# A change to a kernel

A Trainium2 kernel in Tile. Each change is traced through the code before it is run; then its result is given, and at the end why.

## The inputs

From the reference program:

~~~python
D_MODEL = 1024
BATCH = 1
SEQ = 512
DEPTH = 1
CHUNK = 64
Q_BLOCK = 128
EPS = 1e-6
D_MIX = D_MODEL
M_HEADS = 4
M_WIDTH = D_MIX // 2
M_HEAD_DIM = M_WIDTH // M_HEADS
CONV_WIDTH = 4
A_HEADS = 4
A_WIDTH = D_MIX - M_WIDTH
A_HEAD_DIM = A_WIDTH // A_HEADS
A_QK_DIM = A_HEAD_DIM // 2
IN_SIZES = (2 * M_WIDTH, M_WIDTH, M_WIDTH, M_HEADS, M_HEADS, A_WIDTH, A_WIDTH, A_WIDTH)
IN_COLS = sum(IN_SIZES)
IN_SPLITS = tuple(int(s) for s in np.cumsum(IN_SIZES)[:-1])
N_GROUPS = 4
EXPERTS_PER_GROUP = 8
N_EXPERTS = N_GROUPS * EXPERTS_PER_GROUP
TOP_K = 2
D_EXPERT = D_MODEL // 2
MOE_BLOCK = 256
GRID_W = 64
CTX_LEN = 256
D_HYENA = 512
D_GLA = D_MODEL - D_HYENA
GLA_HEADS = 4
GLA_DK = D_GLA // 2
GLA_DV = D_GLA
GLA_HEAD_DK = GLA_DK // GLA_HEADS
GLA_HEAD_DV = GLA_DV // GLA_HEADS
GATE_RANK = 16
GATE_NORMALIZER = 16.0
GLA_CHUNK = 64
SHORT_CONV = 3
FILTER_EMB = 33
FILTER_BANDS = (FILTER_EMB - 1) // 2
FILTER_HIDDEN = 64
FAST_DECAY_PCT = 0.3
SLOW_DECAY_PCT = 1.5
def setup_inputs(seed=0):
    out = dict(first_inputs(seed))
    for name, value in second_inputs(seed + 1).items():
        if name != "x":
            out[name + "_2"] = value
    return out
def setup_inputs(seed=0):
    import zlib
    import numpy as np
    out = dict(_drawn_inputs(seed))
    spreads = {}
    factors = {'b_igate': 64.0,
     'conv_b': 4.113,
     'm_norm_w': 3.022,
     'q_norm_w': 5.212,
     'k_norm_w': 4.299,
     'lambda_q1': 4.993,
     'a_norm_w': 3.586,
     'norm2_w': 3.468,
     'b_group': 5.609,
     'b_expert': 4.018,
     'ctx_2': 5.178,
     'c_ctx_2': 6.718,
     'norm_mlp_2': 20.085,
     'conv_b_2': 20.797,
     'gk_w_fwd_2': 3.276,
     'gk_b_fwd_2': 8.0,
     'gk_w_bwd_2': 3.329,
     'gk_b_bwd_2': 8.0,
     'gla_norm_2': 54.879,
     'norm_mix_2': 2.826,
     'filt_b1_2': 8.0,
     'filt_b2_2': 4.702,
     'filt_b3_2': 4.83,
     'filt_freq_2': 8.0}
    for name, (base, spread) in spreads.items():
        noise = np.random.default_rng([zlib.crc32(name.encode()), seed]).standard_normal(out[name].shape)
        drawn = base * np.exp(spread * noise) if base else spread * noise
        out[name] = __import__('jax').numpy.asarray(drawn.astype(out[name].dtype))
    for name, factor in factors.items():
        out[name] = (out[name] * factor).astype(out[name].dtype)
    return out
~~~

## The kernel

This version passes the check below. Parts that the changes do not touch are left out, as marked.

~~~python
import contextlib
import itertools
import math
import numpy as np
import concourse.bass as bass
import concourse.tile as tile
from concourse import mybir
from concourse.bass import ds
F32 = mybir.dt.float32
F32R = mybir.dt.float32r
BF = mybir.dt.bfloat16
I32 = mybir.dt.int32
AF = mybir.ActivationFunctionType
OP = mybir.AluOpType
# ... lines 15 to 17 left out
NST, DBL, MID, NMAX = 34, 4, 24, 15
SPEC = 13
ORDER = "uuutssgududssududu"
LAST = "uuutssuddddssuuuu"
# ... lines 22 to 31 left out
def rsqrt(g, pool, ss, n, scale, tag):
    *steps, y = rsqrt_steps(g, pool, ss, n, scale, tag)
    for f in steps:
        f()
    return y
def rsqrt_steps(g, pool, ss, n, scale, tag):
# ... lines 38 to 42 left out
    def last():
        g.last = nc.vector.scalar_tensor_tensor(y, t, 1.5, y, op0=OP.add, op1=OP.mult).ins
# ... lines 45 to 51 left out
def roots(g, v, tts):
    V = g.nc.vector
    s1, a, y, t = ([v[:, tt, i:i + 1] for tt in tts] for i in range(1, 5))
# ... lines 55 to 60 left out
    for _ in range(3):
# ... lines 62 to 65 left out
def split_psum(g, hi, lo, ps, scale=None):
# ... lines 67 to 69 left out
        nc.vector.tensor_tensor(lo, ps, hi, op=OP.subtract)
    else:
        nc.scalar.activation(hi, ps, AF.Copy, scale=scale)
        nc.vector.scalar_tensor_tensor(lo, ps, scale, hi, op0=OP.mult, op1=OP.subtract)
def ring(g, kind, shape, dt):
    if kind == "raw" and g.once and g.turn[kind] == g.once[0][0]:
        return g.once.pop(0)[1]
    pools = g.rings[kind]
    pool, tag, bufs = pools[g.turn[kind] % len(pools)]
    g.turn[kind] += 1
    if pool is not g.resid:
        return pool.tile(shape, dt, name=tag, tag=tag, bufs=bufs)
    if bufs == 0:
        g.xraw = pool.tile([128, 2, 2, 512], F32, name="xr", tag=tag, bufs=1)
    return g.xraw[:, bufs]
def xtile(g, shape, name, dt=F32R):
    g.turn_x += 1
    return g.moe.tile(shape, dt, name=name, tag=f"xg{g.turn_x % 3}", bufs=1)
def set_rings(g, extra=(), base=True):
    g.rings = {"raw": [(g.wst, "wraw", g.nraw)] * g.nraw if base else [], "hi": [(g.wst, "whi", g.nhl)], "lo": [(g.wst, "wlo", g.nhl)]}
    g.turn = dict.fromkeys(g.rings, 0)
    for pool, tag, nr, nh in extra:
        g.rings["raw"] += [(pool, tag + "r", nr)] * nr
        if nh:
            g.rings["hi"].append((pool, tag + "h", nh))
            g.rings["lo"].append((pool, tag + "l", nh))
def wload(g, w, k0, nk, c0, ncol):
    raw = ring(g, "raw", [128, 2, 512], F32)
    g.nc.sync.dma_start(raw[:, :nk, :ncol], w[k0:k0 + nk * 128, c0:c0 + ncol].rearrange("(a p) c -> p a c", p=128))
    return raw
def wchunk(g, w, k0, nk, c0, ncol, raw=None, to=None):
    nc = g.nc
    if raw is None:
        raw = wload(g, w, k0, nk, c0, ncol)
# ... lines 104 to 111 left out
    g.nc.tensor.matmul(ps, ah, bh, start=start, stop=False)
    g.nc.tensor.matmul(ps, al, bh, start=False, stop=False)
    g.nc.tensor.matmul(ps, ah, bl, start=False, stop=stop)
def dense_nat(g, xh, xl, w, c0, ncol, evac, nkt=8, kt0=0, ntt=4, tail=0, pre=None, to=None):
# ... lines 116 to 125 left out
        for tt in range(ntt):
# ... lines 127 to 129 left out
    if tail:
        last = [wchunk(g, w, (kt0 + c) * 128, 2, c0, ncol, to=to and [t[:, c - end:c - end + 2, :] for t in to])
                for c in range(end, nkt, 2)]
        for tt in range(ntt):
            for i, (hi, lo) in enumerate(last):
                part(tt, end + 2 * i, hi, lo)
            evac(tt, acc[tt][:, :ncol])
def dense_tr(g, xh, xl, w, c0, ntile, evac, nkt=8, M=128, N=512, first=False):
    acc = [g.ps.tile([128, 512], F32, name="acc", tag="acc", bufs=4) for _ in range(ntile)]
# ... lines 139 to 143 left out
    if first:
        begin = 4
        hl = [wchunk(g, w, c * 128, 2, c0, ntile * M) for c in (0, 2)]
        for n in (slice(0, N // 2), slice(N // 2, N)):
            for c in (0, 2):
                for j in range(ntile):
                    part(j, c, *hl[c // 2], n)
# ... lines 151 to 160 left out
def setup(g):
# ... lines 162 to 169 left out
    g.identf = g.const.tile([128, 128], F32, name="identf")
# ... lines 171 to 173 left out
class Rows:
    def __init__(self, g, name, n):
        self.t = [g.resid.tile([128, 2, n], F32, name=name + i, tag="x" + i, bufs=1) for i in "ab"]
    def __getitem__(self, i):
        return self.t[i[1] // 2][i[0], i[1] % 2, i[2]]
def load_x(g, src):
    g.x = Rows(g, "x", 1024)
    for tt in range(4):
        g.nc.sync.dma_start(g.x[:, tt, :], src[tt * 128:tt * 128 + 128, :])
def mixer1(g, mp):
    nc, A = g.nc, g.A
    xh = g.ahl.tile([128, 8, 512], F32R, name="xh", tag="ahi", bufs=1)
    xl = g.ahl.tile([128, 8, 512], F32R, name="xl", tag="alo", bufs=1)
    w_in = A["w_in"][0]
    def big(name, slot=None):
        return mp.tile([128, 4 * 516], F32, name=name, tag="n8" + (slot or name), bufs=1)
    xT = [big(f"xT{i}", sl)[:, :2048].rearrange("p (a b) -> p a b", a=4) for i, sl in enumerate(("av", "o"))]
    pre = []
    for c in range(0, 8, 2):
        nc.sync.dma_start(xT[c // 4][:, c % 4:c % 4 + 2, :], A["l_xT"][:, c:c + 2, :])
        pre.append(wload(g, w_in, c * 128, 2, 2056, 512))
    load_x(g, A["x"][0])
    x = g.x
    nc.sync.dma_start(g.identf, A["c_ident"])
    def front():
        for c in range(0, 8, 2):
            for kt in (c, c + 1):
                t, sc = xT[kt // 4][:, kt % 4, :], col(g, "norm1_w", kt)
                nc.scalar.activation(xh[:, kt, :], t, AF.Copy, scale=sc)
                nc.vector.scalar_tensor_tensor(xl[:, kt, :], t, sc, xh[:, kt, :], op0=OP.mult, op1=OP.subtract)
# ... lines 204 to 206 left out
    def row_scale():
        ss = mp.tile([128, 4], F32, name="ss1")
        for tt in range(4):
            scr = mp.tile([128, 1024], F32, name="scr4", tag="p", bufs=4)
            if tt % 2:
                nc.vector.scalar_tensor_tensor(scr, x[:, tt, :], 1.0, x[:, tt, :], op0=OP.mult, op1=OP.mult,
                                               accum_out=ss[:, tt:tt + 1])
            else:
                nc.scalar.activation(scr, x[:, tt, :], AF.Square, accum_out=ss[:, tt:tt + 1])
        g.r1 = rsqrt(g, mp, ss, 4, 1.0 / 1024, "r1")
    def row_scale_row(r1):
        pr = g.ps.tile([128, 512], F32, name="pr", tag="t", bufs=4)
        for tt in range(4):
            dg = mp.tile([128, 128], F32, name="dg", tag="dg", bufs=2)
            nc.vector.tensor_scalar(dg, g.identf, r1[:, tt:tt + 1], None, op0=OP.mult)
# ... lines 222 to 231 left out
    def side():
        mod_setup(g)
        yield
    side = side()
    def step():
        next(side, None)
    g.side = front()
    fill(g)
    dense_nat(g, xh, xl, w_in, 2056, 512, nat(aq), pre=pre)
    g.side = ada(g, mp, range(4), 4, "ada")
# ... lines 242 to 259 left out
    for d in range(2):
        c = slice(32 * d, 32 * d + 4)
        nc.vector.tensor_copy(ghi[:, :, c], graw[:, :, d, :])
        nc.vector.tensor_tensor(glo[:, :, c], graw[:, :, d, :], ghi[:, :, c], op=OP.subtract)
    pg = g.ps.tile([128, 512], F32, name="pg", tag="t", bufs=4)
    for kt in range(8):
        mm3(g, pg[:36, :], ghi[:, kt, :], glo[:, kt, :], xh[:, kt, :], xl[:, kt, :], kt == 0, kt == 7)
    step()
    dense_nat(g, xh, xl, w_in, 3080, 512, nat(av))
    step()
    gates = mlstm_gates(g, mp, pg, gb, rb)
    o = big("o")[:, :2048].rearrange("p (a b) -> p a b", a=4)
    step()
# ... lines 273 to 282 stand in the diff
        nc.gpsimd.memset(dst[:, :, 0:4], 0.0)
        def f(j, ps):
            ch = base + j
            u = dst[:, j, :]
            nc.vector.tensor_tensor(u[:, 4:516], ps, rb, op=OP.mult)
            cv = mp.tile([128, 512], F32, name="cv", tag="cv", bufs=2)
            nc.scalar.activation(cv, u[:, 1:513], AF.Identity, scale=col(g, "conv_w", ch), bias=col(g, "conv_b", ch))
            for k in range(1, 4):
                nc.vector.scalar_tensor_tensor(cv, u[:, k + 1:k + 513], col(g, "conv_w", k * 8 + ch), cv, op0=OP.mult, op1=OP.add)
            th = mp.tile([128, 512], F32, name="th", tag="cu", bufs=2)
            nc.scalar.activation(th, cv, AF.Tanh, scale=0.5)
            nc.vector.scalar_tensor_tensor(u[:, 4:516], th, 1.0, cv, op0=OP.add, op1=OP.mult)
        return f
# ... lines 296 to 303 left out
    def evo(tt, ps):
        nr = g.r1h
        nc.scalar.activation(mo[:, tt, :], ps, AF.Tanh, scale=nr[:, tt:tt + 1])
# ... lines 307 to 311 left out
    yh = g.ahl.tile([128, 8, 512], F32R, name="yh", tag="ahi", bufs=1)
    yl = g.ahl.tile([128, 8, 512], F32R, name="yl", tag="alo", bufs=1)
    for src, kt0, nm in ((o, 4, "a_norm_w"), (hm, 0, "m_norm_w")):
        if nm == "a_norm_w":
            sc = mp.tile([128, 1], F32, name="anw")
            nc.vector.tensor_scalar(sc, col(g, nm), 1.0 - LAMBDA_INIT, None, op0=OP.mult)
        else:
            sc = col(g, nm)
        for h in range(4):
            pt = g.ps.tile([128, 512], F32, name="pt", tag="acc" if kt0 else "t", bufs=4)
            for tt in range(4):
                nc.tensor.transpose(pt[:, tt * 128:tt * 128 + 128], src[:, tt, h * 128:h * 128 + 128], g.identf)
            split_psum(g, yh[:, kt0 + h, :], yl[:, kt0 + h, :], pt, sc)
# ... lines 325 to 328 left out
def add_w_out(g, yh, yl, kt0):
    nc = g.nc
    w_out = g.A["w_out"][0]
    for dh in range(2):
        def add(tt, ps, dh=dh):
            xs = g.x[:, tt, dh * 512:dh * 512 + 512]
            nc.vector.tensor_tensor(xs, ps, xs, op=OP.add)
            if kt0 == 0 and dh == 1:
                nc.gpsimd.dma_start(g.xs[tt * 128:tt * 128 + 128, :], g.x[:, tt, :])
        dense_nat(g, yh, yl, w_out, dh * 512, 512, add, nkt=4, kt0=kt0, tail=2 * (kt0 == 0 and dh == 1))
def group_rms(g, mp, src, n, D, scale, tag, big):
    nc = g.nc
    sq = big("sq")[:, :2048].rearrange("p (a b) -> p a b", a=4)
    nc.scalar.activation(sq, src, AF.Square)
    ss = mp.tile([128, n], F32, name=tag + "s", tag=tag + "s")
    nc.vector.tensor_reduce(ss, sq.rearrange("p a (b c) -> p (a b) c", c=D), axis=AX.X, op=OP.add)
    r = rsqrt(g, mp, ss, n, scale, tag)
    v = src.rearrange("p a (b c) -> p (a b) c", c=D)
    nc.vector.tensor_tensor(v, v, r[:, :, None].to_broadcast([128, n, D]), op=OP.mult)
def attention(g, mp, aq, ak, av, o, big):
    nc, A = g.nc, g.A
    lv = mp.tile([128, 4, 64], F32, name="lv", tag="graw", bufs=1)
    nc.scalar.dma_start(lv.rearrange("p a b -> p (a b)"), A["l_lambda"].to_broadcast([128, 256]))
    ld = mp.tile([128, 4], F32, name="ld")
    for i in range(2):
        nc.vector.scalar_tensor_tensor(lv[:, 2 * i, :], lv[:, 2 * i, :], 1.0, lv[:, 2 * i + 1, :], op0=OP.mult,
                                       op1=OP.mult, accum_out=ld[:, i:i + 1])
# ... lines 356 to 367 left out
    qz = big("qz", "sq")[:, :2048].rearrange("p (i c t) -> p i c t", i=2, c=2)
    nc.gpsimd.memset(qz, 0.0)
    for h in range(4):
        hs = slice(h * 128, h * 128 + 128)
        pq = g.ps.tile([128, 512], F32, name="pq", tag="t", bufs=4)
        for tt in range(4):
            nc.tensor.transpose(pq[:, tt * 128:tt * 128 + 128], aq[:, tt, hs], g.identf)
# ... lines 375 to 379 left out
        for tt in range(4):
            nc.tensor.transpose(pk[:, tt * 128:tt * 128 + 128], ak[:, tt, hs], g.identf)
        kT = mp.tile([128, 512], F32, name="kT", tag="kT", bufs=2)
        nc.vector.tensor_scalar(kT, pk, col(g, "k_norm_w"), None, op0=OP.mult)
        for qt in range(4):
# ... lines 385 to 387 left out
            for c in range(2):
# ... lines 389 to 392 left out
                nc.scalar.activation(p[:, c, :n], s[:, :n], AF.Exp, bias=st[:, c:c + 1], accum_out=st[:, 2 + c:3 + c])
# ... lines 394 to 398 left out
            for kb in range(qt + 1):
                nc.tensor.transpose(pa[:, kb * 128:kb * 128 + 128], p[:, 0, kb * 128:kb * 128 + 128], g.identf)
            at = mp.tile([128, 512], F32, name="at", tag="at", bufs=2)
# ... lines 402 to 407 left out
def mlstm_gates(g, mp, pg, gb, rb):
# ... lines 409 to 417 left out
    nc.scalar.activation(sp, sp, AF.Exp, scale=-1.0)
# ... lines 419 to 421 left out
    one = g.ones[0:4, 0:1].to_broadcast([4, 512])
    nc.vector.tensor_tensor_scan(B, one, lf, 0.0, op0=OP.mult, op1=OP.add)
    nc.vector.tensor_tensor(ig, ig, B, op=OP.subtract)
    M = lf
# ... lines 426 to 432 left out
    for tt in range(4):
# ... lines 434 to 441 left out
def mlstm(g, mp, gates, mq, mk, v1, mo, hm, big):
    nc, A = g.nc, g.A
    ac, em, Mh, Ml = gates
    for h in range(4):
# ... lines 446 to 452 left out
        for s in range(4):
            t0 = s * 128
# ... lines 455 to 461 left out
        for tt in range(4):
# ... lines 463 to 475 left out
def routing_setup(g):
# ... lines 477 to 487 left out
    g.iota = p.tile([128, 256], F32, name="iota")
    nc.gpsimd.iota(g.iota, pattern=[[1, 256]], base=0, channel_multiplier=0, allow_small_or_imprecise_dtypes=True)
    g.jm = g.gap.tile([128, 8], F32, name="jm")
    nc.vector.tensor_scalar(g.jm, g.iota[:, 0:8], -16.0, None, op0=OP.add)
    g.before = g.gap.tile([128, 128], BF, name="before")
# ... lines 493 to 495 left out
def routing_rows(g):
    nc, x, tp = g.nc, g.x, g.gap
    ss = tp.tile([128, 4], F32, name="ss2")
# ... lines 499 to 501 left out
    hl = g.ahl.tile([128, 4, 1024], F32R, name="hl", tag="alo", bufs=1)
    for tt in range(4):
# ... lines 504 to 512 left out
    for tt in range(4):
        if tt == 3:
            scales(3, 1)
        for i in range(2):
            pt = g.ps.tile([128, 512], F32, name="pt", tag="t", bufs=4)
# ... lines 518 to 528 left out
    for t in range(4):
        if t == 3:
            h.append(g.gap1.tile([128, 1024], F32, name="h", tag="y", bufs=2))
# ... lines 532 to 535 left out
    for t0, n in ((0, 3), (3, 1)):
        nc.vector.tensor_tensor(lg[:, t0:t0 + n], pl[t0 // 3][:, t0 * 36:(t0 + n) * 36].rearrange("p (a b) -> p a b", b=36),
                                r2[:, t0:t0 + n, None].to_broadcast([128, n, 36]), op=OP.mult)
    g.hh, g.hl, g.lg = hh, hl, lg
def routing(g, first):
    nc, tp, p, lg = g.nc, g.gap, g.moe, g.lg
    nc.vector.tensor_tensor(lg, lg, g.bge[:, None, :].to_broadcast([128, 4, 36]), op=OP.add)
    def new(shape, name, dt=F32):
        return tp.tile(shape, dt, name=name)
# ... lines 545 to 548 left out
    V = nc.vector
    gl = lg[:, :, 0:4]
    gm = new([128, 4], "gm")
    V.tensor_reduce(gm, gl, axis=AX.X, op=OP.max)
    gd = new([128, 4, 4], "gd")
    V.tensor_tensor(gd, gl, bc(gm, 4), op=OP.subtract)
    gc = new([128, 4, 4], "gc")
    V.scalar_tensor_tensor(gc, gd, 0.0, jm(4), op0=OP.is_equal, op1=OP.mult)
    gi = new([128, 4], "gi")
    V.tensor_reduce(gi, gc, axis=AX.X, op=OP.min)
    go = new([128, 4, 4], "go")
    V.tensor_tensor(go, jm(4), bc(gi, 4), op=OP.is_equal)
# ... lines 561 to 565 left out
    V.tensor_reduce(m1, ei, axis=AX.X, op=OP.max)
    V.tensor_tensor(ei, ei, bc(m1, 8), op=OP.subtract)
    c8 = new([128, 4, 8], "c8")
    V.scalar_tensor_tensor(c8, ei, 0.0, jm(8), op0=OP.is_equal, op1=OP.mult)
# ... lines 570 to 575 left out
    V.tensor_reduce(m2, ei, axis=AX.X, op=OP.max)
    V.tensor_tensor(ei, ei, bc(m2, 8), op=OP.subtract)
    V.scalar_tensor_tensor(c8, ei, 0.0, jm(8), op0=OP.is_equal, op1=OP.mult)
# ... lines 579 to 582 left out
    V.scalar_tensor_tensor(v1, ik, 64.0, v1, op0=OP.mult, op1=OP.add)
# ... lines 584 to 590 left out
    for tt in range(4):
# ... lines 592 to 594 left out
    for tt in range(4):
        nc.tensor.matmul(pc[:, 128:160], g.ones_b, both[:, tt, :], start=tt == 0, stop=tt == 3)
    t0 = tp.tile([128, 2, 128], F32, name="t0", tag="t0", bufs=1)
# ... lines 598 to 602 left out
    V.tensor_scalar(g.slot0, rk, 63.5, 8192.0, op0=OP.is_ge, op1=OP.mult)
    V.tensor_tensor(v1, v1, rk, op=OP.add)
    V.tensor_tensor(g.slot0, g.slot0, v1, op=OP.add)
# ... lines 606 to 612 left out
    V.scalar_tensor_tensor(d, cm, 2.5, d, op0=OP.is_le, op1=OP.mult)
    V.tensor_scalar(cm, cm, 2.0, None, op0=OP.min)
    V.tensor_tensor(rank, g.iota[:, 0:32], cm, op=OP.subtract)
    V.tensor_scalar(pos, rank, MID - 0.5, cm[:, 31:32], op0=OP.is_ge, op1=OP.mult)
    V.tensor_tensor(pos, pos, rank, op=OP.add)
    V.scalar_tensor_tensor(rank, cm, MID - 1.0, pos, op0=OP.add, op1=OP.subtract)
    V.tensor_tensor(rank, rank, d, op=OP.mult)
    V.tensor_tensor(pos, pos, rank, op=OP.add)
    sc = new([128, 2, 32], "sc")
    V.tensor_scalar(rank, pos, -float(MID), 0.0, op0=OP.add, op1=OP.max)
    V.tensor_scalar(rank, rank, 2.0, 64.0, op0=OP.min, op1=OP.mult)
# ... lines 624 to 629 left out
    V.tensor_reduce(vc, t1, axis=AX.X, op=OP.add)
# ... lines 631 to 636 left out
    V.tensor_tensor(le, pos[0:1, None, :].to_broadcast([1, 32, 32]), g.iota[0:1, 0:32, None].to_broadcast([1, 32, 32]), op=OP.is_equal)
    nc.gpsimd.tensor_tensor(le, le, g.iota[0:1, None, 0:32].to_broadcast([1, 32, 32]), op=OP.mult)
    eo = new([1, 64], "eo")
    V.tensor_reduce(eo[:, 32:64], le, axis=AX.X, op=OP.add)
    g.eoi = p.tile([1, 64], I32, name="eoi")
    V.tensor_copy(g.eoi[:, 32:64], eo[:, 32:64])
# ... lines 643 to 649 left out
    V.tensor_scalar(ov[:, 2], ov[:, 2], 64.0, 64.0 * NST, op0=OP.mult, op1=OP.add)
    V.tensor_tensor(ov[:, 2], ov[:, 2], sc[:, 0], op=OP.subtract)
    V.tensor_tensor(ov[:, 2], ov[:, 2], sc[:, 1], op=OP.subtract)
    t1 = t1[:, 0]
    v2 = new([128, 8], "v2")
    V.tensor_tensor(t1, oh8, ov[:, 2][:, None, :].to_broadcast([128, 8, 32]), op=OP.mult)
    V.tensor_reduce(v2, t1, axis=AX.X, op=OP.add)
    V.tensor_tensor(v2, v2, vc[:, 1], op=OP.mult)
    g.slot = p.tile([128, 2, 4], F32, name="slot")
    V.tensor_tensor(g.slot.rearrange("p k a -> p (k a)"), vc[:, 0], v2, op=OP.add)
    le = g.yg.tile([1, 16, 32], F32, name="le", tag="G", bufs=1)
    V.tensor_tensor(le, ov[0:1, 1][:, None, :].to_broadcast([1, 16, 32]), g.iota[0:1, 0:16, None].to_broadcast([1, 16, 32]), op=OP.is_le)
# ... lines 662 to 664 left out
    V.tensor_copy(g.eoi[:, 0:17], eo[:, 0:17])
    wt = tp.tile([128, 28], F32, name="wt", tag="t0", bufs=1)
    gx, gs, e2, t2 = wt[:, 0:16].rearrange("p (a b) -> p a b", a=4), wt[:, 16:20], wt[:, 20:24], wt[:, 24:28]
    nc.scalar.activation(gx, gd, AF.Exp)
    nc.scalar.activation(e2, m2, AF.Exp)
    V.tensor_reduce(gs, gx, axis=AX.X, op=OP.add)
    V.reciprocal(gs, gs)
    g.wk = g.b2c.tile([128, 2, 4], F32, name="wk")
    V.tensor_scalar(t2, e2, 1.0, None, op0=OP.add)
    V.reciprocal(t2, t2)
    V.tensor_tensor(g.wk[:, 0], gs, t2, op=OP.mult)
    V.tensor_tensor(g.wk[:, 1], g.wk[:, 0], e2, op=OP.mult)
def onehots(g, pool, sl, n, G):
    nc = g.nc
    bufs = 1
    if G is None:
        G = g.yg.tile([128, 4, 256], F32R, name="G", tag="G", bufs=1)
    else:
        bufs = 2
    a = []
    for tt in range(5):
        if tt < 4:
            a.append(pool.tile([128, 256], F32, name="Ga", tag="t0" if bufs == 2 and tt % 2 else "Ga", bufs=1))
            nc.vector.tensor_scalar(a[tt][:, :n], g.iota[:, :n], sl[:, 0, tt:tt + 1], None, op0=OP.is_equal)
        if tt >= bufs - 1 and (k := tt + 1 - bufs) < 4:
            nc.vector.scalar_tensor_tensor(G[:, k, :n], g.iota[:, :n], sl[:, 1, k:k + 1], a[k][:, :n], op0=OP.is_equal, op1=OP.add)
    return G
def gather(g, pool, slot, b0, nblk, xg, G=None):
    nc = g.nc
    n = nblk * 64
    sl = pool.tile([128, 2, 4], F32, name="sl", tag="sl", bufs=2)
    nc.vector.tensor_scalar(sl, slot, float(-64 * b0), None, op0=OP.add)
    G = onehots(g, pool, sl, n, G)
    t = xtile(g, [128, 8, 256], "xg", F32)
    xg.append(t)
    yield
    for kt in range(8):
        ks = slice(kt * 128, kt * 128 + 128)
        pg = g.ps.tile([128, 512], F32, name="pgx", tag="t", bufs=4)
        for i, src in enumerate((g.hh, g.hl)):
# ... lines 705 to 708 left out
class Chunks:
    def __init__(self, g, e):
        w = g.A["l_moe"]
        self.g, self.raw = g, {}
        self.w = w[e] if isinstance(e, int) else w[ds(e, 1)].rearrange("o p a c -> (o p) a c")
    def load(self, c):
        self.raw[c] = raw = ring(self.g, "raw", [128, 2, 512], F32)
        self.g.nc.sync.dma_start(raw.rearrange("p a b -> p (a b)"), self.w[:, c, :])
    def take(self, c):
        if c not in self.raw:
            self.load(c)
        return self.raw.pop(c)
def expert_block(g, pool, x, chunks, store, keep=False):
    nc = g.nc
    n = x.shape[2]
    def pair():
        p = g.ps.tile([128, 512], F32, name="acc", tag="acc", bufs=4)
        if n == 64:
            return p[0:64, :], p[64:128, :]
        return p, g.ps.tile([128, 512], F32, name="acc", tag="acc", bufs=4)
    def products(ps, lhs, c, first, last):
        raw = chunks.take(c)
        for i in range(2):
            nc.tensor.matmul(ps[i], lhs, raw[:, i, :], start=first, stop=last)
    up, gate = pair()
    for kt in range(8):
        products((up, gate), x[:, kt, :], kt, kt == 0, kt == 7)
        if kt < 7:
            yield
    a, h = (pool.tile([128, 512], F32, name="gu", tag="gu", bufs=3)[0:n] for _ in range(2))
    nc.scalar.activation(a, gate, AF.Silu)
    nc.vector.tensor_tensor(h, up, a, op=OP.mult)
    yield
    pt = g.ps.tile([128, 512], F32, name="pth", tag="t", bufs=4)
    for f in range(4):
        nc.tensor.transpose(pt[:, f * n:f * n + n], h[:, f * 128:f * 128 + 128], g.identf[:n, :n])
    hT = pool.tile([128, 4, 128], F32, name="hT", tag="hT", bufs=2)[:, :, 0:n]
    nc.scalar.activation(hT, pt[:, :4 * n].rearrange("p (a b) -> p a b", a=4), AF.Copy)
    yield
    pd = pair()
    for f in range(4):
        products(pd, hT[:, f, :], 8 + f, f == 0, f == 3)
        if f < 3:
            yield
    y = store if keep else g.yg.tile([128, 1024], F32, name="y", tag="y", bufs=2)[0:n]
    nc.vector.tensor_copy(y[:, 0:512], pd[0])
    nc.scalar.activation(y[:, 512:1024], pd[1], AF.Copy)
    if not keep:
        nc.gpsimd.dma_start(store, y)
    yield
def moe(g, pool, xg):
    nc, A = g.nc, g.A
    eng = mybir.EngineType.SP
    groups = [(b, min(4, MID - b), False) for b in range(0, MID, 4)] + [(MID, 4, True)] + [(b, min(4, NST - b), False) for b in range(MID + 4, NST, 4)]
    def rows(i):
        xg = []
        return gather(g, pool, g.slot1, *groups[i][:2], xg), xg
    place, last, side = 0, None, iter(())
    def chunks():
        nonlocal place
        e = place
        if place >= DBL:
            e = nc.values_load(g.eoi[0:1, 32 + place:33 + place], engines=[eng], min_val=0, max_val=31)
        place += 1
        return Chunks(g, e)
    def run(order, block, ngather=0):
        nonlocal last
        for which in order:
            if which == "u":
                next(block)
            elif which == "s":
                next(side, None)
            elif which == "g":
                for _ in range(ngather):
                    next(steps, None)
# ... lines 784 to 789 stand in the diff
            if i == 7:
                context_norm(g, pool)
            next(steps, None)
            for b in range(0, nb, 2 if double else 1):
                ch = chunks()
                r0, n = (b0 + b) * 64, 128 if double else 64
                block = expert_block(g, pool, xg[0][:, :, b * 64:b * 64 + n], ch, g.Y[r0:r0 + n, :])
                if place == SPEC:
# ... lines 798 to 822 stand in the diff
        for _ in last:
# ... lines 824 to 871 stand in the diff
    g.yk = [g.ahl.tile([128, 2, 2, 1024], F32, name="yk", tag=tag, bufs=1) for tag in ("ahi", "alo")]
    for tt in range(4):
        for k in range(2):
            nc.gpsimd.indirect_dma_start(out=g.yk[tt // 2][:, tt % 2, k, :], out_offset=None, in_=g.Y,
                                         in_offset=bass.IndirectOffsetOnAxis(ap=g.sloti[:, k, tt:tt + 1], axis=0))
# ... lines 877 to 906 stand in the diff
TWO_PI_LO = 2.0 * math.pi - 6.28125
def mod_setup(g):
    nc, p = g.nc, g.b2c
    cc = col(g, "c", n=16)
    g.sc2 = p.tile([128, 16], F32, name="sc2")
    nc.scalar.activation(g.sc2, cc, AF.Tanh, scale=0.5)
    nc.vector.scalar_tensor_tensor(g.sc2, g.sc2, 1.0, cc, op0=OP.add, op1=OP.mult)
    nc.vector.tensor_scalar(g.sc2, g.sc2, 0.5, None, op0=OP.mult)
    g.mod = p.tile([128, 64], F32, name="mod")
def ada(g, pool, cbs, nctx, tag, ptag="acc"):
    nc, A = g.nc, g.A
    w = A["w_ada_2"][0]
    def end(cb, vs, acc):
# ... lines 920 to 925 left out
    last = None
    for cb in cbs:
        vs = (0, 1) if cb < nctx else (0,)
        for c in range(4):
            raw = ring(g, "raw", [128, 2, 512], F32)
            nc.sync.dma_start(raw, w[c * 256:c * 256 + 256, cb * 512:cb * 512 + 512].rearrange("(a p) c -> p a c", p=128))
            if c == 0:
                if last:
                    end(*last)
                acc = [pool.tile([128, 512], F32, name="adac", tag=f"{tag}{v}", bufs=1) for v in vs]
            for k in range(2):
                kt = c * 2 + k
                for v in vs[::-1]:
                    s = g.sc2[:, v * 8 + kt:v * 8 + kt + 1]
                    with g.tc.high_priority(-100):
                        if v == 1 and kt in (1, 3, 5):
                            t = acc[v] if kt == 0 else pool.tile([128, 512], F32, name="adat", tag="adat", bufs=1)
                            nc.scalar.activation(t, raw[:, k, :], AF.Copy, scale=s)
                            if kt:
                                nc.gpsimd.tensor_tensor(acc[v], acc[v], t, op=OP.add)
                        elif kt == 0:
                            nc.vector.tensor_scalar(acc[v], raw[:, k, :], s, None, op0=OP.mult)
                        else:
                            nc.vector.scalar_tensor_tensor(acc[v], raw[:, k, :], s, acc[v], op0=OP.mult, op1=OP.add)
            yield
        last = cb, vs, acc
    yield
    end(*last)
def fill(g):
    if g.side:
        next(g.side, None)
def fill_all(g):
    for _ in g.side or ():
        pass
    g.side = None
def filt_sin(g, a, n, ps, b):
    nc = g.nc
    nc.vector.tensor_scalar(a, ps, col(g, b, P=64), col(g, "filt_freq", P=64), op0=OP.add, op1=OP.mult)
# ... lines 964 to 987 left out
def spectrum(g, pool):
# ... lines 989 to 993 left out
    nc.sync.dma_start(dl, A["c_deltas"].to_broadcast([128, 512]))
# ... lines 995 to 1003 left out
    sq = g.b2d.tile([128, 512], F32, name="sqa", tag="rb", bufs=1)
# ... lines 1005 to 1011 left out
    nc.vector.tensor_copy(alt, sm[:, 6:7].to_broadcast([128, 2]))
    yield
    yield
    def place(name, dt=F32):
        return g.moe.tile([128, 2, 512], dt, name=name, tag="nr", bufs=g.nn)
    g.spec = g.tc.dram_tile([8, 128, 512], F32, name="spec")
    for d, table in enumerate(("c_fcos", "c_fsin")):
        hi, lo = (g.resid.tile([128, 4, 512], F32R, name="f" + n, tag="x" + i, bufs=1) for n, i in (("hi", "a"), ("lo", "b")))
        for i in range(2):
# ... lines 1021 to 1031 left out
            for r in range(2):
                first = not (d or i or r)
                nc.scalar.activation(sq if first else dec[:, r], eo[:, r], AF.Square)
                if not first:
                    nc.gpsimd.tensor_tensor(sq, sq, dec[:, r], op=OP.add)
# ... lines 1037 to 1047 left out
            if i == 1:
                raw = wload(g, A[table], 0, 2, 0, 512)
            yield
        thi, tlo = wchunk(g, A[table], 0, 2, 0, 512, raw, [place("ft" + n, F32R) for n in ("hi", "lo")])
# ... lines 1052 to 1085 left out
def norm_rows(g, pool, x, nt, tag, tmp):
    nc = g.nc
    ss = pool.tile([128, 2, nt], F32, name=tag + "ss", tag=tag + "ss", bufs=1)
    for tt in range(nt):
# ... lines 1090 to 1104 left out
def hidden_T(g, pool, rows, hi, lo, sc, sh):
    nc = g.nc
    n = len(rows) * 128
    for kt in range(8):
        pt = g.ps.tile([128, 512], F32, name="pt", tag="t", bufs=4)
        for tt, x in enumerate(rows):
# ... lines 1111 to 1119 left out
def hidden_T2(g, pool, row, hi, lo, sc, sh, k):
    nc = g.nc
    pt = g.ps.tile([128, 2, 256], F32, name="pt", tag="t", bufs=4)
    t = pool.tile([128, 2, 256], F32, name="hTt", tag="w2", bufs=g.nw2)
    for i in range(2):
        for tt in range(2):
# ... lines 1126 to 1152 left out
    for tt in range(nt):
# ... lines 1154 to 1157 left out
    nc.scalar.activation(e, e, AF.Exp, scale=-1.0)
# ... lines 1159 to 1165 left out
    for tt in range(2):
# ... lines 1167 to 1173 left out
def context_hidden(g, pool):
    nc = g.nc
    cc = pool.tile([128, 8], F32, name="cc", tag="cc", bufs=1)
    nc.vector.scalar_tensor_tensor(cc, g.mod[:, 56:64], 1.0, col(g, "norm_mix", n=8), op0=OP.add, op1=OP.mult)
    h = xtile(g, [128, 8, 256], "hc", F32)
    for k in range(0, 8, 2):
        pt = g.ps.tile([128, 2, 256], F32, name="pt", tag="t", bufs=4)
        for i in range(2):
            for tt in range(2):
                nc.tensor.transpose(pt[:, i, tt * 128:tt * 128 + 128], g.xc[:, tt, (k + i) * 128:(k + i) * 128 + 128], g.identf)
        for i in range(2):
            nc.scalar.activation(h[:, k + i], pt[:, i], AF.Identity, scale=cc[:, k + i:k + i + 1], bias=g.mod[:, 48 + k + i:49 + k + i])
        if k == 2:
            yield
    yield
    gr = g.b2c.tile([33, 512], F32, name="gr", tag="S0", bufs=1)
    pg = g.ps.tile([128, 512], F32, name="pgr", tag="t", bufs=4)
    for kt in range(8):
        nc.tensor.matmul(pg[:32, :256], g.wg2f[:, kt, :], h[:, kt, :], start=kt == 0, stop=kt == 7)
    nc.vector.memset(gr[32:33, :], 1.0)
    nc.scalar.activation(gr[0:32, 0:256], pg[:32, 0:256], AF.Copy)
    g.hc = h, gr
    yield
def context(g, pool):
# ... lines 1198 to 1202 left out
    for tt in range(2):
# ... lines 1204 to 1216 left out
    for out, n in ((kn, 256), (vn, 512)):
        acc = [g.ps.tile([128, 512], F32, name="acc", tag="acc", bufs=4)[:, :n] for _ in range(2)]
        for c in range(0, 8, 2):
            raw = g.pre.pop(0)
# ... lines 1221 to 1223 left out
        for tt in range(2):
            nc.scalar.activation(out[:, tt, :], acc[tt], AF.Copy)
    kw = g.yg.tile([128, 2, 4, 2, 64], F32, name="kw", tag="G", bufs=1)
    for tt in range(2):
# ... lines 1228 to 1231 left out
        for tt in range(2):
# ... lines 1233 to 1241 left out
def mixer2(g, pool):
    nc, A = g.nc, g.A
    w = A["w_in_2"][0]
    def slot(name, tag, dt=F32):
# ... lines 1246 to 1248 left out
    with g.tc.high_priority(200):
        rows = combine(g, pool)
    with g.tc.issue_after(g.last):
# ... lines 1252 to 1254 left out
        g.side = ada(g, pool, range(4, 10), 4, "adaw")
# ... lines 1256 to 1309 left out
            pt = g.ps.tile([128, 512], F32, name="pt", tag="t", bufs=4)
# ... lines 1311 to 1349 left out
        sq = slot("gsq", "8")
        nc.scalar.activation(sq, o, AF.Square)
        ss = pool.tile([128, 16], F32, name="gss")
# ... lines 1353 to 1358 left out
        yg = [slot("ygh", "2", F32R), slot("ygl", "8", F32R)]
        for h in range(4):
            pt = g.ps.tile([128, 512], F32, name="pt", tag="t", bufs=4)
# ... lines 1362 to 1389 left out
        for half in range(2):
            for c in (0, 2):
                hl = wchunk(g, w_out, (4 + c) * 128, 2, half * 512, 512)
# ... lines 1393 to 1415 left out
        for half in range(2):
            hl = [wchunk(g, w_out, c * 128, 2, half * 512, 512) for c in (0, 2)]
# ... lines 1418 to 1423 left out
        with g.tc.manual_schedule(engines={mybir.EngineType.DVE}):
            mlp_in.finish([add(1, tt) for tt in range(4)])
class MlpIn:
    def __init__(self, g, pool):
        self.g, self.pool = g, pool
        self.cc = pool.tile([128, 8], F32, name="cc3")
        g.nc.vector.scalar_tensor_tensor(self.cc, g.mod[:, 32:40], 1.0, col(g, "norm_mlp", n=8), op0=OP.add, op1=OP.mult)
        self.v = pool.tile([128, 4, 5], F32, name="hmv")
# ... lines 1432 to 1437 left out
    def pair(self, p):
        g, v = self.g, self.v
        tt = 2 * p
        roots(g, v, (tt, tt + 1))
        row = self.pool.tile([128, 2, 1024], F32, name="hmx", tag=("s1", "s12")[p], bufs=1)
# ... lines 1443 to 1459 left out
def gla(g, pool, slot, lg, qk, v):
# ... lines 1461 to 1463 left out
    nc.gpsimd.tensor_tensor(dbl, g.ones, g.identf, op=OP.add)
# ... lines 1465 to 1483 left out
    for tt in range(4):
# ... lines 1485 to 1492 left out
    for h in range(4):
        hs = slice(h * 128, h * 128 + 128)
        pq = g.ps.tile([128, 512], F32, name="pq", tag="t", bufs=4)
        for tt in range(4):
# ... lines 1497 to 1501 left out
        for tt in range(4):
# ... lines 1503 to 1521 left out
        for d in range(2):
            for c in range(4):
                for sh in range(2):
                    ss = slice(c * 128 + sh * 64, c * 128 + sh * 64 + 64)
                    t0, t1 = (0, 2) if sh == d else ((1, 2) if d == 0 else (0, 1))
                    nc.tensor.matmul(pa[d][sh * 64:sh * 64 + 64, c, t0:t1, :].rearrange("p a b -> p (a b)"),
                                     z[:, d, ss], qT[:, h, c * 128 + t0 * 64:c * 128 + t1 * 64], start=True, stop=True)
        at = pool.tile([128, 4, 128], F32, name="gat", tag="w2", bufs=g.nw2)
# ... lines 1530 to 1543 left out
def mlp(g, pool, done):
# ... lines 1545 to 1547 left out
    g.side = ada(g, pool, (10, 11), 4, "adam", "t")
    w1, w2 = A["w_mlp1_2"][0], A["w_mlp2_2"][0]
    for fh in range(2):
# ... lines 1551 to 1564 left out
        for half in range(2):
# ... lines 1566 to 1572 left out
            last = fh == 1 and half == 1
            to = [g.ahl.tile([128, 8, 512], F32R, name="wl" + n, tag="a" + n, bufs=1) for n in ("hi", "lo")] if last else None
            with g.tc.manual_schedule(engines={mybir.EngineType.DVE}) if last else contextlib.nullcontext():
                dense_nat(g, mh, ml, w2[fh * 2048:fh * 2048 + 2048, :], half * 512, 512, add, nkt=16, tail=4 * last, to=to)
def final(g, pool, out):
    nc, A = g.nc, g.A
    nf = pool.tile([128, 1024], F32, name="nf")
    nc.sync.dma_start(nf, A["norm_final_2"].rearrange("(o d) -> o d", o=1).to_broadcast([128, 1024]))
    v = pool.tile([128, 4, 5], F32, name="finv")
    h = [slice(i * 512, i * 512 + 512) for i in range(2)]
    def square(half, tt):
        scr = pool.tile([128, 512], F32, name="finq", tag="w2", bufs=g.nw2)
        nc.scalar.activation(scr, g.x[:, tt, h[half]], AF.Square, accum_out=v[:, tt, half:half + 1])
# ... lines 1586 to 1623 left out
def ktiles(w):
    return np.ascontiguousarray(w.reshape(-1, 128, w.shape[-1]).transpose(1, 0, 2))
# ... lines 1626 to 1653 left out
def host_consts():
# ... lines 1655 to 1685 left out
    for nm, fn in (("cos", np.cos), ("sin", np.sin)):
        tab = fn(ang)
        c["c_f" + nm] = tab.astype(f32)
        end = np.zeros((n, 2))
        end[:, 0] = np.tile(sgn, 4) * ((k % 2 == 0) == (nm == "cos"))
        c["c_i" + nm] = np.ascontiguousarray(np.concatenate([tab.T, end], 1).astype(f32))
# ... lines 1692 to 1695 left out
    return c
def build(tc, A, out, dbg=None, stop=None):
    g = Ctx()
    g.tc, g.nc, g.A, g.dbg = tc, tc.nc, A, dbg or {}
    nc = g.nc
    g.nraw, g.nhl, g.nm, g.nn = 5, 2, 10, 2
    g.side, g.pool_lo, g.once, g.turn_x = None, "0", [], -1
    with tc.tile_pool(name="ps", bufs=1, space=PSUM) as g.ps, tc.tile_pool(name="const", bufs=1, reuse_waits="tile") as g.const, \
            tc.tile_pool(name="resid", bufs=1, reuse_waits="tile") as g.resid, tc.tile_pool(name="wst", bufs=1, reuse_waits="tile") as g.wst, \
            tc.tile_pool(name="ahl", bufs=1, reuse_waits="tile") as g.ahl, \
            tc.tile_pool(name="b2c", bufs=1, reuse_waits="tile") as g.b2c, \
            contextlib.ExitStack() as stack:
        set_rings(g)
# ... lines 1709 to 1715 stand in the diff
            gaps = [tc.tile_pool(name=n, bufs=1, side=d, reuse_waits="tile") for n, d in (("gap", "right"), ("gap1", "left"))]
            g.gap, g.gap1 = [p.__enter__() for p in gaps]
            setup2(g)
            routing_setup(g)
            add_w_out(g, yh, yl, 0)
            routing_rows(g)
            gaps[1].__exit__(None, None, None)
            with tc.tile_pool(name="yg", bufs=1, reuse_waits="tile") as g.yg:
                t = g.moe.tile([128, 2, 2, 512], F32, name="x2r", tag="xg2", bufs=1)
                g.once += [(14, t[:, i]) for i in range(2)]
                g.once += [(14, g.yg.tile([128, 2, 512], F32, name="yr", tag="y", bufs=2)) for _ in range(2)]
                xg = []
                routing(g, lambda: [0 for _ in gather(g, g.gap, g.slot0, 0, DBL, xg, G=g.G0)])
                gaps[0].__exit__(None, None, None)
                set_rings(g, [(g.moe, "m", g.nm, 0), (g.moe, "n", g.nn, 0)])
                g.rings["raw"] += [(g.wst, n, g.nhl) for n in ("whi", "wlo")] * g.nhl
                g.rings["raw"] += [(g.resid, "x" + i, j) for i in "ab" for j in range(2)]
                with tc.tile_pool(name="mblk", bufs=1, reuse_waits="tile") as mb:
                    moe(g, mb, xg)
            set_rings(g)
        block2(g, out)
def kernel(**inputs):
# ... lines 1738 to 1742 left out
    for name, a in {**{n: inputs[n] for n in WHOLE}, **laid(inputs), **host_consts()}.items():
        a = np.ascontiguousarray(a)
        arrays[f"in_{name}"] = a
        args[name] = nc.dram_tensor(f"in_{name}", a.shape, mybir.dt.from_np(a.dtype), kind="ExternalInput").ap()
# ... lines 1747 to 1751 left out
~~~

## The check

Each version is built for the chip and then run in the instruction-level simulator with its race detector on. The run must end, and the outputs must be finite and agree with the reference within bounds. A version can fail by a data race, a semaphore race, a deadlock, NaN or inf, wrong values, a read of memory that it has not written, or a refusal by the build. The simulator fills memory that was never written with NaN and refuses most reads of bytes that still belong to an earlier tile. Tile gives a tile its slot at its first write; tiles of one tag take their slots in the order in which the code first writes them, while other ready work may be reordered; a deadlock over slots is found when the kernel is built.

## Change 1, to the kernel above

~~~diff
--- before.py
+++ after.py
@@ -273,10 +273,6 @@
     attention(g, mp, aq, ak, av, o, big)
     load_x(g, A["x"][0])
     x = g.x
-    zz = mp.tile([64, 1024], F32, name="zz", tag="p", bufs=4)
-    nc.gpsimd.memset(zz, 0.0)
-    nc.sync.dma_start(g.Y[64 * NST - 128:64 * (NST + NMAX), :].rearrange("(b p) c -> p b c", p=64),
-                      zz[:, None, :].to_broadcast([64, NMAX + 2, 1024]))
     mq4, mk4 = (big(n)[:, :2064].rearrange("p (a b) -> p a b", a=4) for n in ("mq", "mk"))
     mq, mk = mq4[:, :, 4:516], mk4[:, :, 4:516]
     def conv(base, dst):
@@ -784,6 +780,7 @@
             elif last:
                 next(last)
         last = block
+    nmore = nc.values_load(g.eoi[0:1, 16:17], min_val=0, max_val=NMAX)
     with g.tc.manual_schedule(engines={mybir.EngineType.PE}):
         for i, (b0, nb, double) in enumerate(groups[:-1]):
             steps, nxt = rows(i + 1)
@@ -798,25 +795,15 @@
                     g.rings["raw"] = [r for r in g.rings["raw"] if r[0] is not g.resid and r[1] != "nr"]
                     side = spectrum(g, pool)
                 run(ORDER, block, 8 * (2 if double else 1) // nb)
-                before = ch
             xg = nxt
         for _ in side:
             pass
-    load_x(g, g.xs)
-    first = chunks()
-    for c in LAST.replace("t", "").replace("s", ""):
-        if c == "u":
-            first.load(len(first.raw))
-        else:
-            before.load(8 + len(before.raw))
-    more_blocks(g, pool)
-    spare = [g.moe.tile([128, 2, 512], F32, name="spare", tag="nr", bufs=g.nn) for _ in range(2)]
-    keep = spare[0].rearrange("p a b -> p (a b)")
-    b0 = groups[-1][0]
-    side = itertools.chain(last_slots(g, pool, b0, spare[1]), context_hidden(g, pool))
-    with g.tc.manual_schedule(engines={mybir.EngineType.PE}):
+        load_x(g, g.xs)
+        spare = [g.moe.tile([128, 2, 512], F32, name="spare", tag="nr", bufs=g.nn) for _ in range(2)]
+        keep = spare[0].rearrange("p a b -> p (a b)")
+        side = itertools.chain(last_slots(g, pool, groups[-1][0], spare[1]), context_hidden(g, pool))
         for b in range(2):
-            block = expert_block(g, pool, xg[0][:, :, b * 64:b * 64 + 64], chunks() if b else first, keep[b * 64:b * 64 + 64], keep=True)
+            block = expert_block(g, pool, xg[0][:, :, b * 64:b * 64 + 64], chunks(), keep[b * 64:b * 64 + 64], keep=True)
             run(LAST, block)
             if b == 0:
                 gathered(g)
@@ -824,48 +811,53 @@
             pass
         for _ in side:
             pass
-    last_rows(g, keep)
+    more_blocks(g, pool, nmore)
+    add_rows(g, keep, g.wl)
+    squares(g)
     context_load(g)
     context(g, pool)
-def more_blocks(g, pool):
-    nc = g.nc
-    kept = g.rings, g.turn, g.turn_x
-    set_rings(g, [(g.moe, "n", g.nn, 0)], base=False)
-    n = nc.values_load(g.eoi[0:1, 16:17], min_val=0, max_val=NMAX)
-    slt = pool.tile([128, 2, 4], F32, name="slt", tag="slt", bufs=1)
-    nc.vector.tensor_scalar(slt, g.slot, float(-64 * NST), None, op0=OP.add)
+def more_blocks(g, pool, n):
+    nc, V = g.nc, g.nc.vector
+    kept = g.turn_x
+    set_rings(g, [(g.moe, "m", g.nm, 0)], base=False)
+    slt = pool.tile([128, 2, 4], F32, name="slt", tag="sl", bufs=2)
+    V.tensor_scalar(slt, g.slot, float(-64 * NST), None, op0=OP.add)
     with g.tc.For_i(0, n) as i:
         xg = []
         for _ in gather(g, pool, slt, 0, 1, xg):
             pass
         e = nc.values_load(g.eoi[0:1, ds(i, 1)], engines=[mybir.EngineType.SP], min_val=0, max_val=31)
-        for _ in expert_block(g, pool, xg[0][:, :, 0:64], Chunks(g, e), g.Y[ds(i * 64 + 64 * NST, 64), :]):
+        y = g.yg.tile([128, 1024], F32, name="y", tag="y", bufs=2)[0:64]
+        for _ in expert_block(g, pool, xg[0][:, :, 0:64], Chunks(g, e), y, keep=True):
             pass
-        nc.vector.tensor_scalar(slt, slt, -64.0, None, op0=OP.add)
-    g.rings, g.turn, g.turn_x = kept
+        add_rows(g, y, slot_weights(g, pool, slt, g.yg.tile([128, 2, 512], F32, name="lwt", tag="y", bufs=2), 64))
+        V.tensor_scalar(slt, slt, -64.0, None, op0=OP.add)
+    set_rings(g)
+    g.turn_x = kept
+def slot_weights(g, pool, sl, t, n):
+    V = g.nc.vector
+    w = t[:, 0, :4 * n].rearrange("p (a b) -> p a b", a=4)
+    for tt in range(4):
+        a = pool.tile([128, 256], F32, name="lw", tag="Ga", bufs=1)
+        for k in range(2):
+            V.tensor_scalar(a[:, k * n:k * n + n], g.iota[:, 0:n], sl[:, k, tt:tt + 1], g.wk[:, k, tt:tt + 1], op0=OP.is_equal, op1=OP.mult)
+        V.tensor_tensor(w[:, tt], a[:, 0:n], a[:, n:2 * n], op=OP.add)
+    pt = g.ps.tile([128, 512], F32, name="pw", tag="t", bufs=4)
+    for tt in range(4):
+        g.nc.tensor.transpose(pt[:n, tt * 128:tt * 128 + 128], w[:, tt], g.identf)
+    g.nc.scalar.activation(t[:n, 1], pt[:n], AF.Copy)
+    return t[:n, 1]
 def last_slots(g, pool, b0, spare):
     V = g.nc.vector
-    sl, a, b = (pool.tile([128, 2, 4], F32, name="ls", tag=tag, bufs=n) for tag, n in (("slt", 1), ("sl", 2), ("sl", 2)))
+    sl, a = (pool.tile([128, 2, 4], F32, name="ls", tag="sl", bufs=2) for _ in range(2))
     V.tensor_scalar(sl, g.slot, -64.0 * b0, None, op0=OP.add)
-    V.tensor_scalar(a, sl, -0.5, None, op0=OP.is_ge)
-    V.tensor_scalar(b, sl, 127.5, None, op0=OP.is_le)
-    V.tensor_tensor(a, a, b, op=OP.mult)
-    V.tensor_scalar(a, a, -1.0, 1.0, op0=OP.mult, op1=OP.add)
-    V.tensor_tensor(b, g.slot, a, op=OP.mult)
+    g.wl = slot_weights(g, pool, sl, spare, 128)
+    V.tensor_scalar(a, sl, -0.5, None, op0=OP.is_le)
+    V.tensor_tensor(sl, g.slot, a, op=OP.mult)
     g.sloti = g.b2c.tile([128, 2, 4], I32, name="sloti")
-    V.tensor_copy(g.sloti, b)
-    wt = spare[:, 0].rearrange("p (a b) -> p a b", a=4)
-    for tt in range(4):
-        t = pool.tile([128, 256], F32, name="lw", tag="Ga", bufs=1)
-        for k in range(2):
-            V.tensor_scalar(t[:, k * 128:k * 128 + 128], g.iota[:, 0:128], sl[:, k, tt:tt + 1], g.wk[:, k, tt:tt + 1], op0=OP.is_equal, op1=OP.mult)
-        V.tensor_tensor(wt[:, tt], t[:, 0:128], t[:, 128:256], op=OP.add)
-    V.tensor_tensor(g.wk, g.wk, a, op=OP.mult)
-    pt = g.ps.tile([128, 512], F32, name="pw", tag="t", bufs=4)
-    for tt in range(4):
-        g.nc.tensor.transpose(pt[:, tt * 128:tt * 128 + 128], wt[:, tt], g.identf)
-    g.wl = spare[:, 1]
-    g.nc.scalar.activation(g.wl, pt, AF.Copy)
+    V.tensor_copy(g.sloti, sl)
+    g.wy = pool.tile([128, 2, 4], F32, name="wy")
+    V.tensor_tensor(g.wy, g.wk, a, op=OP.mult)
     yield
 def gathered(g):
     nc = g.nc
@@ -877,30 +869,43 @@
     for tt in range(4):
         for k in range(2):
             x = g.x[:, tt, :]
-            nc.vector.scalar_tensor_tensor(x, g.yk[tt // 2][:, tt % 2, k, :], g.wk[:, k, tt:tt + 1], x, op0=OP.mult, op1=OP.add)
-def last_rows(g, y):
+            nc.vector.scalar_tensor_tensor(x, g.yk[tt // 2][:, tt % 2, k, :], g.wy[:, k, tt:tt + 1], x, op0=OP.mult, op1=OP.add)
+def add_rows(g, y, w):
     for tt in range(4):
         for h in (slice(0, 512), slice(512, 1024)):
             ps = g.ps.tile([128, 512], F32, name="pc", tag="acc" if h.start else "t", bufs=4)
-            g.nc.tensor.matmul(ps, g.wl[:, tt * 128:tt * 128 + 128], y[:, h], start=True, stop=True)
+            g.nc.tensor.matmul(ps, w[:, tt * 128:tt * 128 + 128], y[:, h], start=True, stop=True)
             x = g.x[:, tt, h]
             g.nc.vector.tensor_tensor(x, x, ps, op=OP.add)
+class Bits:
+    def __init__(self, t):
+        self.t, self.n = t, 0
+    def tile(self, shape, dt, name, tag=None):
+        self.n += shape[1]
+        return self.t[:, self.n - shape[1]:self.n]
+def squares(g):
+    bits = Bits(g.yk[0][:, 0, 1, :])
+    ss = bits.tile([128, 4], F32, name="css")
+    for tt in range(4):
+        g.nc.scalar.activation(g.yk[tt // 2][:, tt % 2, 0, :], g.x[:, tt, :], AF.Square, accum_out=ss[:, tt:tt + 1])
+    r = []
+    for t0, n in ((0, 3), (3, 1)):
+        y = rsqrt(g, bits, ss[:, t0:t0 + n], n, 1.0 / 1024, f"hl{n}")
+        r += [y[:, i:i + 1] for i in range(n)]
+    g.rx = r
 def combine(g, pool):
     nc = g.nc
     rows = []
-    ss = pool.tile([128, 4], F32, name="css")
+    for tag in ("3", "12", "9"):
+        pool.tile([128, 4, 512], F32, name="later", tag="s" + tag, bufs=1)
+    t = [pool.tile([128, 2, 1024], F32, name="xn", tag=tag, bufs=1) for tag in ("s1", "s2")]
     for tt in range(4):
-        nc.scalar.activation(g.yk[tt // 2][:, tt % 2, 0, :], g.x[:, tt, :], AF.Square, accum_out=ss[:, tt:tt + 1])
-    t = [pool.tile([128, 2, 1024], F32, name="xn", tag=tag, bufs=1) for tag in ("s1", "s2")]
-    for t0, n in ((0, 3), (3, 1)):
-        r = rsqrt(g, pool, ss[:, t0:t0 + n], n, 1.0 / 1024, f"hl{n}")
-        for tt in range(t0, t0 + n):
-            row, x, sc = t[tt // 2][:, tt % 2, :], g.x[:, tt, :], r[:, tt - t0:tt - t0 + 1]
-            if tt == 1:
-                nc.scalar.activation(row, x, AF.Copy, scale=sc)
-            else:
-                g.last = nc.vector.tensor_scalar(row, x, sc, None, op0=OP.mult).ins
-            rows.append(row)
+        row, x = t[tt // 2][:, tt % 2, :], g.x[:, tt, :]
+        if tt == 1:
+            nc.scalar.activation(row, x, AF.Copy, scale=g.rx[tt])
+        else:
+            g.last = nc.vector.tensor_scalar(row, x, g.rx[tt], None, op0=OP.mult).ins
+        rows.append(row)
     return rows
 MAGIC = 12582912.0
 TWO_PI_HI = 6.28125
@@ -1709,7 +1714,7 @@
         setup(g)
         with tc.tile_pool(name="mx1", bufs=1, reuse_waits="tile") as mp:
             g.xs = tc.dram_tile([512, 1024], F32, name="xs")
-            g.Y = tc.dram_tile([64 * (NST + NMAX), 1024], F32, name="ybuf")
+            g.Y = tc.dram_tile([64 * (NST - 2), 1024], F32, name="ybuf")
             yh, yl = mixer1(g, mp)
         g.b2d = stack.enter_context(tc.tile_pool(name="b2d", bufs=1, reuse_waits="tile"))
         with tc.tile_pool(name="moe", bufs=1, reuse_waits="tile") as g.moe:
~~~

### Trace

1. The hunks, in order.
- mixer1: the `zz` tile (tag "p"), its memset and the zero-fill DMA into `g.Y` are removed.
- moe: `nmore` is loaded before the manual schedule. `load_x`, `spare` and the last two blocks move into the first `manual_schedule`. The preloads of `first` and `before` go. New tail: `more_blocks`, `add_rows(g, keep, g.wl)`, `squares`.
- more_blocks: raw ring on tag "mr", `slt` on tag "sl" (bufs 2), `y` and `lwt` on `g.yg` tag "y" (bufs 2), result added straight into `g.x`.
- slot_weights (new): tag "Ga", PSUM tag "t". last_slots: new mask `a`, new tile `g.wy`, `g.wk` left unmasked.
- gathered uses `g.wy`. add_rows takes `w`. `Bits` and `squares` put `ss` and the rsqrt temporaries in `g.yk[0][:, 0, 1, :]`. combine reads `g.rx` and declares three unused "later" tiles.
- build: `g.Y` shrinks to `64 * (NST - 2)` rows.

2. Bounds of `g.Y`. It now has 64·32 = 2048 rows. With MID = 24, NST = 34 the groups are b0 = 0, 4, …, 20 (4 each), (24, 4, double), (28, 4), (32, 2). `groups[:-1]` stores rows 0 to (28+3)·64+63 = 2047. The double group stores r0 = 1536 and 1664, 128 rows each, filling 1536–1791. Every row 0–2047 is written, none beyond; the last group uses `keep=True` and stores nothing.

3. Does the gather need the removed zero fill? The fill covered rows 64·34−128 = 2048 up to 3135, which no longer exist. In last_slots `sl = slot − 2048`, and `a = (sl <= -0.5)` is 1 only for slot ≤ 2047. `V.tensor_tensor(sl, g.slot, a, op=OP.mult)` gives an index in 0–2047, and masked entries read row 0, written by block 0, with weight `g.wy` = 0. The indirect DMA's `in_=g.Y` spans only written rows. Ordering: the stores are `nc.gpsimd.dma_start(store, y)`; the Trainium skill, "DMA: Bandwidth & Descriptors", states that a shared queue does not order two DMAs, so the order must come from the read-after-write dependency on the DRAM tile. The store of block 31 is emitted while `run(LAST, block)` for b = 0 drains `last`: LAST holds four "d", and ORDER holds five of them, leaving the question whether the store precedes `gathered(g)`.

4. Counting yields. expert_block yields 7 times in the up loop, then after h (8), hT (9), down f = 0, 1, 2 (10–12), and store (13). ORDER "uuutssgududssududu" has u: 3+1+1+1+1+1 = 8, d: 4, t: 1. The count of five in step 3 was wrong: "t" and "d" both fall to `elif last: next(last)`, 5 steps together. So a block takes 8 steps as current and 5 as `last`, 13 in all. LAST "uuutssuddddssuuuu" has u: 8, t+d: 5. Block 31's store is thus traced inside `run` for b = 0, before `gathered(g)`. The "ss" in that run executes last_slots first, so `g.sloti` and `g.wy` are written before gathered reads them.

5. Weights and order of additions. slot_weights runs before `sl` is overwritten. For n = 128, `t[:, 0, :512]` as 4×128 and `t[:128, 1]` equal the old code. Slots 2048–2175 are covered by `g.wl`, slots ≤ 2047 by `g.wy`, and slots ≥ 2176 by the loop: `slt = slot − 2176`, compared with `iota[:, 0:64]`, lowered by 64 after add_rows. Trip 0 takes 2176–2239, trip i takes 2176+64i onward. Negative values match nothing. `g.wk` is unmasked, as slot_weights needs, and wy is 0 for those slots, so nothing is counted twice.

6. Shapes in the loop, n = 64. `w` is [128, 4, 64]; the transpose of [128, 64] with the full `identf` gives `pt[:64, 128 cols]`, and four of them fill all 512 columns that `activation(t[:n, 1], pt[:n])` reads. add_rows contracts `w[0:64, 128]` with `y[0:64, 512]`, both from partition 0, with start and stop true, into one bank. The DVE add has one PSUM input. `keep=True` makes expert_block write both halves of `y` before that. Reading `t[:,0]` and writing `t[:,1]` touches disjoint bytes.

7. Slots in the loop. Tag "sl", bufs 2: `slt` lives over the whole loop and gather's `sl` takes the other slot; last_slots' `sl` and `a` have finished their reads earlier. Tag "y", bufs 2: `y` and `lwt` are both live until add_rows ends, exactly two. Tag "mr" has 10 slots for 12 chunks, each freed by its matmuls, and no "mr" tile is held across the loop since all static blocks are drained. "nr" holds `keep` and `spare[1]` across the loop, and the loop no longer uses "nr". xtile: the count is 0 for the first gather, 1–8 for rows(1..8), 9 for `hc` (tag xg0, live until context). The loop takes 10, tag xg1, last used by group 7 and free. No cycle arises, and `g.turn_x = kept` restores 9.

8. `g.x` after the move. `load_x(g, g.xs)` takes tags "xa", "xb" after spectrum's hi/lo, and `for _ in side` drains spectrum just before. Within the PE manual schedule the matmuls that the load waits on are earlier in PE order. The reset of rings: `set_rings(g)` now precedes `context_load`, whose lines are left out, as are context's; `g.pre` draws from the base ring of 5 slots against four pops per pass, and the exact count cannot be formed.

9. Bits. `g.yk[0][:, 0, 1, :]` was written by the gather and read by gathered's additions, so reuse is a write-after-read within one tile. The Square outputs go to `[..., 0, :]`, disjoint from the k = 1 row for tt = 0. `ss` takes columns 0–3 and later tiles follow on. rsqrt_steps' body is left out, so whether its `tile` calls fit `tile(self, shape, dt, name, tag=None)` and whether all are F32 is not visible. `g.yk` sits in `g.ahl`, open through block2; `g.rx` is read in combine, before the "ahi" slot can be released. Each `rows` entry depends only on `g.x` and `g.rx`.

10. The "later" tiles are never written, so they get no slot and hold nothing. `nmore` reads `g.eoi[0:1, 16:17]`, written in routing by `V.tensor_copy(g.eoi[:, 0:17], ...)` before moe. Space: `wy` adds 32 B per partition, "slt" leaves.

11. Weighing. No printed line shows a fault. The riskiest new access is the indirect gather from `g.Y` without the zero fill; `V.tensor_scalar(a, sl, -0.5, None, op0=OP.is_le)` holds every index within the 2048 written rows. The remaining exposure is a build refusal or slot deadlock from lines left out (Bits, context_load, the merged manual schedule). The version is expected to pass.

Verdict before the run: it passes the check (chance of passing: 66 in 100).

### Result

The version deadlocked.

~~~text
DeadlockException: Deadlock detected!
Tile yk_6417 (needed by I-6421, InstDMACopy from kernel.py::867) is waiting for a slot of tag 'ahi' of pool 'ahl' (bufs=1); all of that tag's slots are held by hh_2620.
Tile yk_6418 (needed by I-6433, InstDMACopy from kernel.py::867) is waiting for a slot of tag 'alo' of pool 'ahl' (bufs=1); all of that tag's slots are held by hl_2621.
Tile wraw_6843 (needed by I-6844, InstDMACopy from kernel.py::98) is waiting for a slot of tag 'wraw' (without tag= or offset=, a tile's tag is its name) of pool 'wst' (bufs=5); all of that tag's slots are held by wraw_6833, wraw_6835, wraw_6837, wraw_6839, wraw_6841.
If the tiles on a line above must be live at the same time, raise bufs= for their tag or give some of them another tag.
  line 1753, in kernel: with tile.TileContext(nc) as tc:
~~~

## Trying a fix

Line one: yk_6417 waits for tag 'ahi', held by hh_2620; line two: yk_6418 for 'alo', held by hl_2621. Both tags have bufs=1. `gather` reads `g.hh, g.hl`. The change calls `more_blocks` after `gathered(g)`, so the loop's gather still reads hh and hl when the yk tiles need their slots. The loop's `add_rows` adds to `g.x` after `gathered`'s additions, which need yk: a cycle. Line three's wraw_6843 finds five holders; it likely is `context_load`, limited by `set_rings(g)` and stuck behind the loop. With yk in these one-slot tags, the loop must finish before `gathered`, yet after `load_x`. That fits between the two PE schedules, where the old kernel had it. Since the last blocks then load weights afterwards, rings and turns must be restored too. More bufs would need space for a second pair.

~~~diff
--- before.py
+++ after.py
@@ -799,8 +799,10 @@
         for _ in side:
             pass
-        load_x(g, g.xs)
-        spare = [g.moe.tile([128, 2, 512], F32, name="spare", tag="nr", bufs=g.nn) for _ in range(2)]
-        keep = spare[0].rearrange("p a b -> p (a b)")
-        side = itertools.chain(last_slots(g, pool, groups[-1][0], spare[1]), context_hidden(g, pool))
+    load_x(g, g.xs)
+    more_blocks(g, pool, nmore)
+    spare = [g.moe.tile([128, 2, 512], F32, name="spare", tag="nr", bufs=g.nn) for _ in range(2)]
+    keep = spare[0].rearrange("p a b -> p (a b)")
+    side = itertools.chain(last_slots(g, pool, groups[-1][0], spare[1]), context_hidden(g, pool))
+    with g.tc.manual_schedule(engines={mybir.EngineType.PE}):
         for b in range(2):
             block = expert_block(g, pool, xg[0][:, :, b * 64:b * 64 + 64], chunks(), keep[b * 64:b * 64 + 64], keep=True)
@@ -812,5 +814,4 @@
         for _ in side:
             pass
-    more_blocks(g, pool, nmore)
     add_rows(g, keep, g.wl)
     squares(g)
@@ -819,5 +820,5 @@
 def more_blocks(g, pool, n):
     nc, V = g.nc, g.nc.vector
-    kept = g.turn_x
+    kept = g.rings, g.turn, g.turn_x
     set_rings(g, [(g.moe, "m", g.nm, 0)], base=False)
     slt = pool.tile([128, 2, 4], F32, name="slt", tag="sl", bufs=2)
@@ -833,6 +834,5 @@
         add_rows(g, y, slot_weights(g, pool, slt, g.yg.tile([128, 2, 512], F32, name="lwt", tag="y", bufs=2), 64))
         V.tensor_scalar(slt, slt, -64.0, None, op0=OP.add)
-    set_rings(g)
-    g.turn_x = kept
+    g.rings, g.turn, g.turn_x = kept
 def slot_weights(g, pool, sl, t, n):
     V = g.nc.vector
~~~

The loop's gather becomes the last reader of hh and hl before yk is written, so both slots free. Across the loop the pending block holds one "gu" tile of three, the loop takes two; the last group's xg2 stays while the loop takes xg0; "y" needs both slots, and both are free. Context again draws from the earlier, larger ring. Left to risk are the early `nmore`, the `Bits` storage and left-out lines; passing is more likely than not. Chance of passing: 77 in 100.

The patched version passed the check.

The run confirms that the patch cures the deadlock, for the check only, since it was not run on a chip. The loop no longer sits at the tail, and the last two blocks leave the first PE schedule. "rings and turns must be restored too" is too strong: `set_rings(g)` also leaves a raw ring, of five slots. No run tested that hunk alone, and the `wraw_6843` reading rests on left-out lines.

## Why change 1 failed

The rule comes from the check's description and the message: a tile gets its slot at its first write, and a one-slot tag frees only when its holder is finished. Before the change `more_blocks(g, pool)` stood ahead of `gathered(g)`, so the last reads of `g.hh` and `g.hl` preceded the first writes of `g.yk`.

On a chip. The build stops while the instructions are being ordered, so no program exists and nothing reaches a chip.

The trace in hindsight. Step 7 went wrong with "No cycle arises". It counted four tags that the loop allocates ("sl", "y", "mr", xg1) and "nr", which the loop no longer uses. It did not list the older tiles that the moved loop reads.

Step 9 reached `g.yk` but wrote that it "was written by the gather", assuming it already had its slot. It then examined only the later release of "ahi".

Three printed places showed the fault:
- `hl = g.ahl.tile(..., tag="alo", bufs=1)` in `routing_rows`
- `enumerate((g.hh, g.hl))` in `gather`
- `for tag in ("ahi", "alo")` in `gathered`

Step 1 noted the new tail, but no step compared it with the old order. The allocation of `hh` is left out, but `hl` alone suffices.

Step 11's "No printed line shows a fault" is therefore false, and so is its placing of the remaining slot-deadlock risk in lines left out. The counts in steps 2, 4 and 5 hold, and step 4 corrected step 3's five. The trace named no second fault, and the patched version's pass shows none behind this one.

To carry over. When a block is moved later, list every older tile it reads or writes, since the move can lengthen that tile's life. For each such tile, check whether the code now first writes, before the moved block, as many further tiles of its tag as would need its slot; with `bufs=1` one is enough. The order deadlocks where the moved block must in turn wait for work that needs the new tile, as the loop's additions to `g.x` wait here for those in `gathered`.
